# A change to a kernel

A Trainium2 kernel in raw Bass. Each change is traced through the code before it is run; then its result is given, and at the end why.

## The inputs

From the reference program:

~~~python
D_MODEL = 1024
BATCH = 1
SEQ = 128
DEPTH = 2
DEC_BATCH = 1
DEC_SEQ = 128
PAST_LEN = 128
GRID_W = 64
NA_HEADS = 8
NA_HEAD_DIM = 64
NA_WIDTH = NA_HEADS * NA_HEAD_DIM
NA_WIN_ROWS_MAX = 8
NA_WIN_COLS = 16
NA_QBLOCK_COLS = NA_WIN_COLS
NA_KBAND_COLS = 2 * NA_WIN_COLS
ROPE_BASE = 10000.0
CTX_QBLOCK = 128
SSM_HEADS = 8
SSM_HEAD_DIM = 64
SSM_INNER = SSM_HEADS * SSM_HEAD_DIM
SSM_GROUPS = 2
SSM_STATE = 64
SSM_CONV = 3
SSM_CONV_DIM = SSM_INNER + 2 * SSM_GROUPS * SSM_STATE
SSM_CHUNK = 128
GMLP_GROUPS = 4
GMLP_WIDTH = 512
GMLP_CHUNK = 128
GMLP_GROUP_DIM = GMLP_WIDTH // GMLP_GROUPS
N_BRANCHES = 3
MOE_GROUPS = 4
MOE_EXPERTS_PER_GROUP = 8
MOE_EXPERTS = MOE_GROUPS * MOE_EXPERTS_PER_GROUP
MOE_TOP_K = 2
MOE_D_FF = 256
DEEPNORM_ALPHA = (2 * DEPTH) ** 0.25
DEEPNORM_BETA = (8 * DEPTH) ** -0.25
LN_EPS = 1e-5
RMS_EPS = 1e-5
OFF_Q = 0
OFF_K = OFF_Q + NA_WIDTH
OFF_V = OFF_K + NA_WIDTH
OFF_Z = OFF_V + NA_WIDTH
OFF_XBC = OFF_Z + SSM_INNER
~~~

The reference program's inputs, by name, type and shape:

~~~text
x_prompt: float32 [1, 128, 1024]
x_sample: float32 [1, 128, 1024]
cache_k: float32 [1, 2, 8, 128, 64]
cache_v: float32 [1, 2, 8, 128, 64]
state_ssm: float32 [1, 2, 2, 8, 64, 64]
c: float32 [1, 1024]
c_ctx: float32 [1024]
w_ada: float32 [2, 1024, 6144]
b_ada: float32 [2, 6144]
w_in: float32 [2, 1024, 6928]
na_rpb: float32 [2, 8, 15, 31]
ssm_conv_w: float32 [2, 3, 768]
ssm_conv_b: float32 [2, 768]
ssm_a_log: float32 [2, 2, 8]
ssm_dt_bias: float32 [2, 2, 8]
ssm_d: float32 [2, 8]
ssm_norm_g: float32 [2, 512]
gmlp_ln_g: float32 [2, 512]
gmlp_ln_b: float32 [2, 512]
gmlp_ws: float32 [2, 4, 128, 128]
gmlp_bs: float32 [2, 4, 128]
w_branch: float32 [2, 3, 512, 1024]
w_o: float32 [2, 1024, 1024]
ln_g: float32 [2, 2, 1024]
ln_b: float32 [2, 2, 1024]
moe_w_coarse: float32 [2, 1024, 4]
moe_w_fine: float32 [2, 1024, 32]
moe_w1: float32 [2, 32, 1024, 256]
moe_w3: float32 [2, 32, 1024, 256]
moe_w2: float32 [2, 32, 256, 1024]
~~~

## The kernel

This version passes the check below. Parts that the changes do not touch are left out, as marked.

~~~python
from contextlib import ExitStack
import numpy as np
import concourse.bass as bass
from concourse import mybir
F32 = mybir.dt.float32
F32R = mybir.dt.float32r
BF16 = mybir.dt.bfloat16
I32 = mybir.dt.int32
ALU = mybir.AluOpType
ACT = mybir.ActivationFunctionType
X = mybir.AxisListType.X
P = 128
D = 1024
DC = D // P
L = 2
# ... lines 16 to 21 left out
HEADS = 8
HD = 64
NW = HEADS * HD
BC = NW // P
RPB_R, RPB_C = 15, 31
N_ADA = 6
E = 32
EG, EPG = 4, 8
FF = 256
HALF = NW
OFF = dict(q=0, k=512, v=1024, z=1536, xbc=2048, tail=2560, u=2832, gv=3344, gate=3856)
TAIL = 272
SLOTS = 4
PIECE = 2048
GATES = [[("gate", b, n, h) for n in range(2) for h in range(2)] for b in range(3)]
BRANCH = [[("branch", b, n) for n in range(2)] for b in range(3)]
PAIRS = N_ADA // 2
def ada(l, pair, first=0, end=DC):
    return [("ada", l, pair, c) for c in range(first, end)]
def halves(*names):
    return [(w, h) for w in names for h in range(2)]
FILL = halves("z", "xbc", "tail", "u", "gv") + GATES[0][:2]
SCAN_FILL = GATES[2][1:] + GATES[1]
def layer_pieces(l):
# ... lines 46 to 54 stand in the diff
    return out
PIECES = [layer_pieces(l) for l in range(L)]
RAW_KINDS = ("ada", "ws")
SPLIT = [p for p in PIECES[0] if p[0] not in RAW_KINDS]
ORDER = (0, 2, 1)
PARTS = 3
NE = EG * EPG
BODY = [("up", 0, 0), ("up", 0, 1)]
for _e in range(1, NE):
    BODY += [("up", _e, 0), ("up", _e, 1), ("down", _e - 1)]
BODY += [("down", NE - 1)]
for _p in PIECES:
    assert len(_p) % SLOTS == 0 and [p for p in _p if p[0] not in RAW_KINDS] == SPLIT
assert len(BODY) % SLOTS == 0 and len(SPLIT) % PARTS == 0 and len(BODY) % PARTS == 0
ROUNDS = 2
def incs(piece):
    return 32 if piece[0] == "up" else 16
def slot_count(pieces, k):
    return sum(incs(pieces[i]) for i in range(k % SLOTS, k + 1, SLOTS))
LOAD_A = [[slot_count(p, k) for k in range(len(p))] for p in PIECES]
LOAD_B = [slot_count(BODY, k) for k in range(len(BODY))]
FULL_A = [a[-SLOTS:] for a in LOAD_A]
FULL_B = LOAD_B[-SLOTS:]
RAW_AT = [[p.index(key) for key in SPLIT] for p in PIECES]
WIDTH = [{"tail": 4 * TAIL, "router": DC * 36}.get(p[0], PIECE) for p in SPLIT]
# ... lines 80 to 89 left out
N_LOAD = [Loop([FULL_A[l][i] for l in range(L)], FULL_B[i]) for i in range(SLOTS)]
N_SLOT = Loop([len(p) // SLOTS for p in PIECES], len(BODY) // SLOTS)
# ... lines 92 to 95 left out
def make_plan(l):
# ... lines 97 to 99 left out
    def odd(name):
        plan.append((name, side[0][side[1] % len(side[0])]))
        side[1] += 1
# ... lines 103 to 107 left out
    def accumulate(name):
        plan.append((name, ADA_BANK))
    if l == 0:
        accumulate("ada0")
    sides(5, 6, 7)
    odd("adaT0")
    for s in range(2):
        for h in range(2):
            even(f"x1T{s}{h}")
    for w in "qkv":
        for s in range(2):
            even(f"{w}{s}")
    for n in ("ws", "h0", "rows"):
        odd(n)
    for n in ("z0", "z1", "xbc0", "xbc1", "xbc2", "dt", "u0", "u1", "gv0", "gv1"):
        even(n)
    def gates(b):
        for h in range(2):
            for s in range(2):
                even(f"gate{b}{h}{s}")
    def turned(b):
        for s in range(2):
            odd(f"yT{b}{s}") if b == 0 else plan.append((f"yT{b}{s}", (6, 4)[b - 1] + s))
    def branch(b):
        for n in range(2):
            for s in range(2):
# ... lines 134 to 144 stand in the diff
            odd(f"pw{s}{g}")
# ... lines 146 to 152 stand in the diff
    odd("sp0"), odd("sp1")
    odd("ac0"), odd("ac1")
    for s in range(2):
        odd(f"cb{s}0"), odd(f"cb{s}1")
        odd(f"xs{s}")
    odd("bt")
    odd("st0"), odd("st1")
    for n in range(8):
        plan.append((f"seg{n}", 4 + n % 2))
        if n % 4 == 3:
            plan.append((f"y{n // 4}", 6 + n // 4))
# ... lines 164 to 170 stand in the diff
    sides(5, 6, 7)
    for s in range(2):
        for h in range(2):
            odd(f"mT{s}{h}")
# ... lines 175 to 181 stand in the diff
    if l < L - 1:
        accumulate("ada_next")
    for s in range(2):
        for h in range(2):
            odd(f"x2T{s}{h}")
    odd("rt")
    for s in range(2):
        for h in range(2):
            odd(f"x2h{s}{h}")
    odd("rank")
    for s in range(2):
        for h in range(2):
            odd(f"x2l{s}{h}")
    for s in range(2):
        for h in range(2):
            plan.append((f"moe{s}{h}", 2 * s + h))
    for s in range(2):
        for h in range(2):
            plan.append((f"g2_{s}{h}", 4 + 2 * s + h))
    return plan
PLAN = [make_plan(l) for l in range(L)]
USE, USES = [], []
for _plan in PLAN:
    _use, _n = {}, [0] * 8
# ... lines 206 to 262 left out
def hybrid_backbone(nc, A, O):
    with ExitStack() as ctx:
# ... lines 265 to 269 left out
        raw = sb("raw", [P, SLOTS, PIECE])
# ... lines 271 to 274 left out
        cT = sb("cT", [P, DC, 32])
        cs = sb("cs", [P, 2, DC])
        mods = [sb(f"mod{l}", [P, N_ADA, DC, 2]) for l in range(L)]
        badas = [sb(f"bada{l}", [P, N_ADA, DC]) for l in range(L)]
# ... lines 279 to 311 left out
        hTh, hTl, xgh1, xgl1 = region(
            "tokens", 16,
            ("hTh", [P, DC, 2 * P], F32R, 0), ("hTl", [P, DC, 2 * P], F32R, 8),
            ("xgh1", [P, DC, P], F32R, 0), ("xgl1", [P, DC, P], F32R, 8))
        (q, k, v, gate1, z, u, gv, gate, merged,
         x2h, x2l, xgh0, xgl0, ygh, ygl, selg, selT0, selT1, hTTh, hTTl, sil, hid) = region(
# ... lines 318 to 329 left out
            ("xgh0", [P, DC, P], F32R, 16),
            ("xgl0", [P, DC, P], F32R, 20),
# ... lines 332 to 364 left out
        slot_full = [sem(f"slot_full{i}") for i in range(SLOTS)]
        slot_free = [sem(f"slot_free{i}") for i in range(SLOTS)]
# ... lines 367 to 494 left out
        def _(sp):
            def source(l, piece):
                kind = piece[0]
                if kind == "ada":
                    at, pair, c = piece[1:]
                    w = lay(A["w_ada"], at).rearrange("(p c) n -> p c n", c=DC)
                    return w[:, c:c + 1, pair * PIECE:(pair + 1) * PIECE]
                if kind == "ws":
                    return lay(A["gmlp_ws"], l).rearrange("g i j -> i g j")
                w = lay(A["w_in"], l).rearrange("(p c) n -> p c n", c=DC)
# ... lines 505 to 513 left out
                if kind == "wo":
                    w = lay(A["w_o"], l).rearrange("(p c) n -> p c n", c=DC)
                    return w[:, 2 * piece[1]:2 * piece[1] + 2, :]
                return lay(A["router"], l).rearrange("(p c) n -> p c n", c=DC)
            sp.dma_start(cs[:, 0, :], A["c_ctx"].rearrange("(p c) -> p c", c=DC)).then_inc(cond_in, 16)
            sp.dma_start(cs[:, 1, :], A["c"][0].rearrange("(p c) -> p c", c=DC)).then_inc(cond_in, 16)
            for l in range(L):
                for i, piece in enumerate(PIECES[l]):
                    src = source(l, piece)
                    n = src.shape[1] * src.shape[2]
                    dst = raw[:, i % SLOTS, 0:n].rearrange("p (c n) -> p c n", n=src.shape[2])
                    sp.wait_ge(slot_free[i % SLOTS], N_SLOT.mixer(l, i // SLOTS + 1))
                    sp.dma_start(dst, src).then_inc(slot_full[i % SLOTS], 16)
                    if l == 0 and i == SLOTS - 1:
# ... lines 528 to 530 left out
                def load_round(tally, rnd):
                    for i, (kind, e, *h) in enumerate(BODY):
                        s = i % SLOTS
                        sp.wait_ge(slot_free[s], N_SLOT.moe(l, rnd, i // SLOTS + 1))
                        if kind == "up":
                            for n, w in enumerate(("moe_w1", "moe_w3")):
                                src = A[w][l, e].rearrange("(p c) f -> p (c f)", c=DC)
# ... lines 538 to 541 left out
                def loads_used():
                    for s in range(SLOTS):
                        sp.wait_ge(slot_free[s], N_SLOT.moe(l, 1, 1))
# ... lines 545 to 553 left out
        def _(pool):
            pool.sem_inc(stores_done, 1)
            for l in range(L):
                pool.dma_start(badas[l][:, :, :], lay(A["b_ada"], l).rearrange("(s p c) -> p s c", s=N_ADA, c=DC)).then_inc(bada_in, 16)
# ... lines 558 to 604 left out
        @block.tensor
        def _(pe):
            ident = C["ident"]
            owed = []
            def behind(ins):
                if owed:
                    ins.then_inc(owed.pop(), 1)
                assert not owed
                return ins
            def mm(*args, **kw):
                return behind(nc.tensor.matmul(*args, **kw))
            def turn(*args):
                return behind(nc.tensor.transpose(*args))
            def raw_piece(l, key):
                i = PIECES[l].index(key)
                pe.wait_ge(slot_full[i % SLOTS], N_LOAD[i % SLOTS].mixer(l, LOAD_A[l][i]))
                return raw[:, i % SLOTS, :]
            def release_raw(l, key):
                owed.append(slot_free[PIECES[l].index(key) % SLOTS])
            def accumulate(l, name, key):
                c = key[3]
                w = raw_piece(l, key)
                t = bank_free(pe, l, name) if c == 0 else bank[ADA_BANK]
                for j in range(4):
# ... lines 629 to 635 stand in the diff
                rows = ada_row[:, :].rearrange("k (p c) -> k c p", c=DC)
                for c in range(DC):
                    for half in range(2):
                        ins = mm(t[64 * half:64 * half + 64, 4 * c:4 * c + 4], rows[:, c, :], C["pick"][:, 4 * half:4 * half + 4],
                                 start=True, stop=True)
                fills(ins, f"adaT{pair}")
                owed.append(ada_turned)
            def parts(l, key, width):
                i = SPLIT.index(key)
                pe.wait_ge(part_low[i % PARTS], N_PART.mixer(l, i // PARTS + 1))
                n = min(PIECE // width, DC) * width
                return [w[i % PARTS][:, 0:n].rearrange("p (c n) -> p c n", n=width) for w in (wh, wl)]
            def release(key):
                owed.append(part_free[SPLIT.index(key) % PARTS])
            def mm3(out, a, b, start, stop):
                mm(out, a[0], b[0], start=start, stop=False, skip_group_check=True)
                mm(out, a[0], b[1], start=False, stop=False, skip_group_check=True)
                return mm(out, a[1], b[0], start=False, stop=stop, skip_group_check=True)
            def tokens(c, s):
                return [t[:, c, s * P:(s + 1) * P] for t in (hTh, hTl)]
            def turn4(l, name, chunks, rows=P, width=P):
                b = bank_free(pe, l, name)
                if rows != P or width != P:
                    pe.sem_inc(pe_waited, 1)
# ... lines 660 to 662 left out
            def turn_x(l, which):
                for s in range(2):
                    pe.wait_ge(x_ready, 4 * l + 2 * (which == "x2T") + s + 1)
                    xv = x[:, s, :].rearrange("t (p c) -> t c p", c=DC)
# ... lines 667 to 709 left out
            def branch(l, b):
                for n in range(2):
                    w = parts(l, ("branch", b, n), 512)
                    for s in range(2):
                        if n == 0:
                            pe.wait_ge(turned_low, l * 10 + 2 * ORDER.index(b) + s + 1)
# ... lines 716 to 734 left out
            for key in ada(0, 0):
                accumulate(0, "ada0", key)
            pe.wait_ge(once, 48)
            for l in range(L):
                def turn_small():
# ... lines 740 to 742 left out
                    release_raw(l, ("ws",))
# ... lines 744 to 748 left out
                            ins = turn(hb[:, o:o + HD], h0_in[:, r, j].rearrange("p g n -> p (g n)"), ident[0:HD, 0:HD])
                    fills(ins, "h0")
                    turn4(l, "rows", [rows_in[:, :]], rows=28)
                turn_mod(l, 0)
                turn_x(l, "x1T")
                pe.wait_ge(hT_ready, 4 * l + 1)
                for key in "qkv":
                    simple(l, key)
                turn_small()
                def fill(key):
                    if key[0] == "gate":
                        gate_part(l, *key[1:])
                    elif key[0] == "xbc":
                        channels(l, key, key[1], ("xbc0", "xbc1"), 512, ((0, 128), (256, 384)))
                    elif key[0] == "tail":
                        channels(l, key, key[1], ("xbc2",), TAIL, ((0, 128),), extra="dt")
                    else:
                        project_half(l, key, key[1], [f"{key[0]}0", f"{key[0]}1"])
                pe.wait_ge(qv_act, 3 * l + 3)
                pe.wait_ge(qk_dve, 3 * l + 3)
                for i, (s, g) in enumerate(UNITS):
                    heads = range(4 * g, 4 * g + 4)
                    turn4(l, f"qT{s}{g}", [q[:, s, h * HD:(h + 1) * HD] for h in heads], width=HD)
                    turn4(l, f"kT{s}{g}", [k[:, s, h * HD:(h + 1) * HD] for h in heads], width=HD)
# ... lines 773 to 779 stand in the diff
                        for h in range(4):
# ... lines 781 to 792 stand in the diff
                        hh = 4 * g + h
                        ins = mm(t[:, h * HD:(h + 1) * HD], pT[:, 0, h, :], v[:, s, hh * HD:(hh + 1) * HD],
                                 start=True, stop=not s)
                        if s:
# ... lines 797 to 803 stand in the diff
                pe.wait_ge(ws_ready, l + 1)
                pe.wait_ge(gvn, l + 1)
                for s in range(2):
                    t = bank_free(pe, l, f"sp{s}")
                    for g in range(4):
                        ins = mm(t[:, g * P:(g + 1) * P], wsT[:, g, :], gv[:, s, g * P:(g + 1) * P], start=True, stop=True)
                    fills(ins, f"sp{s}")
                pe.wait_ge(dtA_ready, l + 1)
                for s in range(2):
                    t = bank_free(pe, l, f"ac{s}")
                    for i, m in enumerate(("upto", "since", "after", "before")):
                        r = i % 2
                        ins = mm(t[:, 8 * i:8 * i + 8], C[m], dtx[:, 9, s, 8 * r:8 * r + 8], start=True, stop=True)
                    fills(ins, f"ac{s}")
                pe.wait_ge(xbc_ready, 3 * l + 3)
                for s in range(2):
                    for g in range(2):
                        t = bank_free(pe, l, f"cb{s}{g}")
                        r = slice(g * HD, (g + 1) * HD)
                        ins = mm(t[:, 0:P], xbc[r, 4, s * P:(s + 1) * P], xbc[r, 5, s * P:(s + 1) * P], start=True, stop=True)
                        fills(ins, f"cb{s}{g}")
                    turn4(l, f"xs{s}", [xbc[:, m, s * P:(s + 1) * P] for m in range(4)])
                turn4(l, "bt", [xbc[:, 4, 0:P]])
                fill(GATES[2][0])
# ... lines 828 to 835 left out
                for n in range(9):
# ... lines 837 to 841 left out
                            ins = mm(t[:, i * P:(i + 1) * P], dtx[:, 9, s, 8 * r + h:8 * r + h + 1].to_broadcast([P, P]),
                                     C["upto" if r == 0 else "since"], start=True, stop=True)
                        fills(ins, f"seg{n}")
                    if 1 <= n < 8:
                        fill(SCAN_FILL[n - 1])
                    if n >= 1:
                        m = n - 1
                        s, j = m // 4, m % 4
                        if m == 0:
                            pe.wait_ge(xs_ready, 2 * l + 2)
                            pe.wait_ge(h0_ready, l + 1)
                        if j == 0:
                            yb = bank_free(pe, l, f"y{s}")
                        pe.wait_ge(W_ready, 8 * l + m + 1)
                        for i in range(4):
                            h, r = 2 * j + i // 2, i % 2
                            o = yb[:, h * HD:(h + 1) * HD]
                            ins = mm(o, W[:, m % 2, i, :], xs[:, s, h * HD:(h + 1) * HD], start=r == 0, stop=r == 1 and not s)
                            if s:
                                gp = slice((h // 4) * HD, (h // 4 + 1) * HD)
                                ins = mm(o, ctS[gp, m % 2, i, :], h0T[gp, r, h % 4, :], start=False, stop=r == 1)
                        if j == 3:
                            fills(ins, f"y{s}")
                            owed.append(y_sem)
# ... lines 866 to 880 stand in the diff
                    for h in range(2):
                        turn4(l, f"mT{s}{h}", [mv[:, 4 * h + i, :] for i in range(4)])
                residual_rows(l, 2, "g1_")
                for s in range(2):
                    for h in range(2):
                        bank_free(pe, l, f"wo{s}{h}")
                pe.wait_ge(turned_low, l * 10 + 10)
                for i in range(4):
                    w = parts(l, ("wo", i), 1024)
                    for s in range(2):
                        for h in range(2):
                            for c in range(2):
                                ins = mm3(bank[2 * s + h][:, :], tokens(2 * i + c, s),
                                          [p[:, c, h * 512:(h + 1) * 512] for p in w], i == 0 and c == 0, i == 3 and c == 1)
# ... lines 895 to 902 stand in the diff
                turn_x(l, "x2T")
                if l < L - 1:
                    for c in range(4, DC):
                        accumulate(l, "ada_next", ("ada", l + 1, 0, c))
                pe.wait_ge(zero_ready, l + 1)
                zeros = tmp[:, 0:256].bitcast(BF16)
                for s in range(2):
                    for h in range(2):
                        t = bank_free(pe, l, f"moe{s}{h}")
                        mm(t[:, :], zeros[:, 0:P], zeros, start=True, stop=False, skip_group_check=True)
                w = parts(l, ("router",), 36)[0]
                both = wh[SPLIT.index(("router",)) % PARTS][:, 0:2 * DC * 36].rearrange("p (a c n) -> p c a n", a=2, c=DC)
                t = bank_free(pe, l, "rt")
                for s in range(2):
                    pe.wait_ge(hT_ready, 4 * l + 3 + s)
                    for c in range(DC):
                        high, low = tokens(c, s)
                        mm(t[:, s * 72:s * 72 + 72].rearrange("p (a n) -> p a n", a=2), high, both[:, c], start=c == 0, stop=False,
                           skip_group_check=True)
                        ins = mm(t[:, s * 72:s * 72 + 36], low, w[:, c, :], start=False, stop=c == DC - 1, skip_group_check=True)
                fills(ins, "rt")
                release(("router",))
                def turn_back(which, src):
                    for s in range(2):
# ... lines 927 to 961 left out
                def one_round(tally, rnd):
                    def body_parts(key):
                        i = BODY.index(key)
                        pe.wait_ge(part_low[i % PARTS], N_PART.moe(l, rnd, i // PARTS + 1))
                        return [w[i % PARTS] for w in (wh, wl)]
                    def hand_back(key):
                        freed = part_free[BODY.index(key) % PARTS]
# ... lines 969 to 1034 left out
        def _(act):
# ... lines 1036 to 1038 left out
            def take_row(l, pair, name):
                t = bank_full(act, l, name)
                at, k = (l + 1, 0) if name == "ada_next" else (l, pair)
                if PAIRS * at + k:
                    act.wait_ge(ada_turned, PAIRS * at + k)
                frees(A_(ada_row[:, :], t[:, :], ACT.Copy), name)
                act.drain().then_inc(ada_rows, 1)
            take_row(0, 0, "ada0")
            for l in range(L):
                mod = mods[l]
                def convert_to(i):
                    while cut[0] <= i:
                        j = cut[0]
                        r, c = RAW_AT[l][j] % SLOTS, j % PARTS
# ... lines 1053 to 1057 left out
                def ahead(key):
                    convert_to(min(SPLIT.index(key) + PARTS - 1, len(SPLIT) - 1))
                cut = [0]
                def modulate(sec, which, n):
# ... lines 1062 to 1073 left out
                    for s in range(2):
                        if s:
                            act.wait_ge(hT_full, 2 * l + n + 1)
                        A_(hTh[:, :, s * P:(s + 1) * P], merged[:, s, :].rearrange("p (c t) -> p c t", c=DC),
# ... lines 1078 to 1105 left out
                def branch_turned(b):
                    if b:
                        bank_full(act, l, f"br{ORDER[ORDER.index(b) - 1]}11")
                    for s in range(2):
                        t = bank_full(act, l, f"yT{b}{s}")
                        A_(yTh[:, :, s * P:(s + 1) * P], t[:, :].rearrange("p (c t) -> p c t", c=BC),
                           ACT.Copy).then_inc(turned_high, 1)
                def filled(n):
                    if n == 1:
                        for s in range(2):
                            take(f"z{s}", z[:, s, :], ACT.Silu, z_ready)
                    if n in (3, 5):
                        for m in ((0, 1) if n == 3 else (2,)):
                            act.wait_ge(conv_done, 3 * l + m + 1)
                            A_(xbc[:, 2 * m:2 * m + 2, :], xbc[:, 2 * m:2 * m + 2, :], ACT.Silu).then_inc(xbc_ready, 1)
                    if n == 6:
                        act.wait_ge(dt_in, l + 1)
                        A_(dtx[:, 2], dtx[:, 1], ACT.Exp, scale=-1.0)
                        A_(hrow[:, 16:32], hrow[:, 16:32], ACT.Exp)
                        act.drain()
                        A_(dtx[:, 3], dtx[:, 2], ACT.Ln, bias=1.0).then_inc(dt_ln, 1)
                    if n == 7:
                        for s in range(2):
                            take(f"u{s}", u[:, s, :], ACT.Gelu, gelu_u)
                    if n == 9:
                        for s in range(2):
                            take(f"gv{s}", gv[:, s, :], ACT.Gelu, gelu_v)
                    if n == 11:
# ... lines 1134 to 1139 stand in the diff
                    A_(S[:, :, 0:w], S[:, :, 0:w], ACT.Exp, scale=HD ** -0.5)
                    act.drain().then_inc(prob, 1)
                    ahead(FILL[3 * i + 1])
                    filled(3 * i)
                    filled(3 * i + 1)
                    for n, name in enumerate([f"pw{s}{g}"] + ([f"pc{g}"] if s else [])):
                        t = bank_full(act, l, name)
                        frees(A_(pT[:, n], t[:, :].rearrange("p (h t) -> p h t", h=4), ACT.Copy), name)
                    act.drain().then_inc(pT_ready, 1)
# ... lines 1149 to 1155 stand in the diff
                square_root(0)
                ahead(("branch", 0, 0))
                ahead(("branch", 0, 1))
                act.wait_ge(rem_ready, l + 1)
                A_(acs[:, 0, 16:32], acs[:, 0, 16:32], ACT.Exp).then_inc(rem_exp, 1)
                for s in range(2):
                    take(f"xs{s}", xs[:, s, :], ACT.Copy, xs_ready)
                ahead(GATES[2][0])
                for r in range(2):
                    if r == 0:
                        act.wait_ge(stores_done, l + 1)
                    t = bank_full(act, l, f"st{r}")
                    frees(A_(stout[:, r, :, :], t[0:HD, :].rearrange("p (h n) -> p h n", h=HEADS), ACT.Copy), f"st{r}")
                    act.drain().then_inc(st_ready, 1)
                for n in range(8):
                    if n >= 4:
                        t = bank_full(act, l, f"seg{n}")
                        if n >= 5:
                            act.wait_ge(ct_done, 4 * l + n - 4)
                        A_(eb[:, :, :], t[:, :].rearrange("p (i t) -> p i t", i=4), ACT.Exp)
                        act.drain().then_inc(eb_exp, 1)
                    act.wait_ge(seg_in, 8 * l + n + 1)
                    A_(seg[:, n % 2], seg[:, n % 2], ACT.Exp)
                    act.drain().then_inc(seg_exp, 1)
                    if n:
                        ahead(SCAN_FILL[n - 1])
                    if n in (2, 4, 6):
                        gate_take(*((2, 0), (2, 1), (1, 0))[n // 2 - 1])
                gate_take(1, 1)
                branch_turned(2)
                ahead(("branch", 2, 0))
# ... lines 1187 to 1193 stand in the diff
                        A_(hTh[:, 4 * h:4 * h + 4, s * P:(s + 1) * P], t[:, :].rearrange("p (c t) -> p c t", c=4),
                           ACT.Copy).then_inc(turned_high, 1)
                ahead(("wo", 3))
                square_root(2)
                modulate(3, "x2T", 1)
                if l < L - 1:
                    take_row(l, 0, "ada_next")
                for n in range(2):
                    act.wait_ge(rt_in, 2 * l + n + 1)
                    w = rtr[:, :, 0:4] if n == 0 else rtr[:, :, 40:41]
                    A_(w, w, ACT.Exp).then_inc(rt_exp, 1)
                    if n == 0:
                        for s in range(2):
                            for h in range(2):
                                name = f"x2h{s}{h}"
                                t = bank_full(act, l, name)
                                frees(A_(x2h[:, s, h * 512:(h + 1) * 512], t[:, :], ACT.Copy), name)
                                act.drain().then_inc(x2_ready, 1)
                def one_round(tally, rnd):
                    def piece(j):
                        if j < len(BODY):
                            r, c = j % SLOTS, j % PARTS
                            act.wait_ge(slot_full[r], N_LOAD[r].moe(l, rnd, LOAD_B[j]))
                            act.wait_ge(part_free[c], N_PART.moe(l, rnd, j // PARTS + 1))
# ... lines 1218 to 1259 left out
        def _(dve):
# ... lines 1261 to 1264 left out
            for s in free + slot_free:
# ... lines 1266 to 1297 left out
            def modulation(l, pair):
                if PAIRS * l + pair == 0:
                    dve.wait_ge(bada_in, 16 * L)
                t = bank_full(dve, l, f"adaT{pair}")
                frees(tt(mods[l][:, 2 * pair:2 * pair + 2].rearrange("p a c s -> p c a s"),
                         t[:, 0:4 * DC].rearrange("p (c a s) -> p c a s", a=2, s=2),
                         bc(badas[l][:, 2 * pair:2 * pair + 2].rearrange("p a c -> p c a"), 3, 2), ALU.add), f"adaT{pair}")
                if pair != 1:
                    sec = 1 if pair == 0 else 4
                    drain()
                    V.tensor_scalar(mods[l][:, sec], mods[l][:, sec], 1.0, None, ALU.add)
                drain().then_inc(mod_ready, 1)
            for l in range(L):
                mod = mods[l]
                def convert_to(i):
                    while cut[0] <= i:
                        j = cut[0]
                        r, c = RAW_AT[l][j] % SLOTS, j % PARTS
# ... lines 1316 to 1319 left out
                        drain().then_inc(slot_free[r], 1)
                        cut[0] += 1
                def ahead(key):
                    convert_to(min(SPLIT.index(key) + PARTS - 1, len(SPLIT) - 1))
                cut = [0]
                def modulate(sec, which, n):
# ... lines 1326 to 1333 left out
                    for s in range(2):
                        dve.wait_ge(hT_high, 4 * l + 2 * n + s + 1)
                        tt(hTl[:, :, s * P:(s + 1) * P], merged[:, s, :].rearrange("p (c t) -> p c t", c=DC),
# ... lines 1337 to 1343 left out
                def branch_turned(b):
                    for s in range(2):
                        cols_ = slice(s * P, (s + 1) * P)
                        turned(2 * ORDER.index(b) + s, f"yT{b}{s}", yTh[:, :, cols_], yTl[:, :, cols_])
                def residual_rows(which):
                    for s in range(2):
                        for h in range(2):
                            t = bank_full(dve, l, f"{which}{s}{h}")
                            gs = gate[:, s, :].rearrange("t (p c) -> t c p", c=DC)[:, 4 * h:4 * h + 4, :]
# ... lines 1353 to 1376 left out
                modulation(l, 0)
# ... lines 1378 to 1451 left out
                        convolve(1)
                    if n == 5:
                        convolve(2)
                        step_in()
                    if n == 10:
                        steps()
                def merge(b):
                    dve.wait_ge(gate_ready, l * 12 + 4 * ORDER.index(b) + 4)
                    gates_ = gate1 if b == 1 else gate
                    for h in range(2):
                        hs = slice(h * 512, (h + 1) * 512)
                        for s in range(2):
                            t = bank_full(dve, l, f"br{b}{h}{s}")
                            out = merged[:, s, hs] if b == 0 else tmp[:, s * 512:(s + 1) * 512]
                            frees(tt(out, t[:, :], gates_[:, s, hs], ALU.mult), f"br{b}{h}{s}")
                        if b:
                            drain()
                            tt(merged[:, :, hs], merged[:, :, hs], tmp[:, :].rearrange("t (s n) -> t s n", s=2), ALU.add)
                            drain()
                    drain().then_inc(merge_done, 1)
                ahead(FILL[0])
                for i, (s, g) in enumerate(UNITS):
                    for dst, name in [(qT, f"qT{s}{g}"), (kT, f"kT{s}{g}")] + ([(cTk, f"cT{g}")] if s else []):
                        t = bank_full(dve, l, name)
# ... lines 1476 to 1481 stand in the diff
                    if i:
                        bank_full(dve, l, f"pc{g - 1}" if s and g else f"pw{0}{1}" if s else "pw00")
                    if s:
                        w = 2 * P
                        V.scalar_tensor_tensor(out=S[:, :, P:2 * P], in0=bias[:, 4 * g:4 * g + 4, :], scalar=HD ** 0.5,
                                               in1=bc(C["window"], 1, 4), op0=ALU.mult, op1=ALU.add)
                        drain()
                        frees(tt(S[:, :, 0:P], t3, S[:, :, P:2 * P], ALU.add), f"sw{s}{g}")
                        drain()
                        t = bank_full(dve, l, f"sc{g}")
                        frees(V.tensor_copy(S[:, :, P:2 * P], t[:, :].rearrange("t (h k) -> t h k", h=4)), f"sc{g}")
                        drain()
                        V.tensor_reduce(small[:, 20:24], S[:, :, :], X, ALU.max)
                        drain()
                        tt(S[:, :, :], S[:, :, :], bc(small[:, 20:24], 2, w), ALU.subtract)
                    else:
                        V.tensor_reduce(small[:, 20:24], t3, X, ALU.max)
                        drain()
                        frees(tt(S[:, :, 0:P], t3, bc(small[:, 20:24], 2, w), ALU.subtract), f"sw{s}{g}")
                    drain().then_inc(smax, 1)
                    filled(3 * i)
                    ahead(FILL[3 * i + 1])
                    dve.wait_ge(prob, l * 4 + i + 1)
                    V.tensor_reduce(small[:, 24:28], S[:, :, 0:w], X, ALU.add)
                    drain()
                    V.reciprocal(small[:, 28:32], small[:, 24:28])
                    drain()
                    filled(3 * i + 1)
                    ahead(FILL[3 * i + 2])
                    t = bank_full(dve, l, f"o{s}{g}")
                    frees(tt(q[:, s, g * 256:(g + 1) * 256].rearrange("t (h d) -> t h d", h=4),
                             t[:, 0:256].rearrange("t (h d) -> t h d", h=4), bc(small[:, 28:32], 2, HD), ALU.mult), f"o{s}{g}")
                    if i == 3:
# ... lines 1515 to 1521 stand in the diff
                ahead(("branch", 0, 0))
                ahead(("branch", 0, 1))
                merge(0)
                dve.wait_ge(gelu_u, 2 * l + 2)
                for s in range(2):
                    t = bank_full(dve, l, f"sp{s}")
                    for g in range(4):
                        gs = slice(g * P, (g + 1) * P)
                        ins = V.scalar_tensor_tensor(out=u[:, s, gs], in0=t[:, gs], scalar=cols[:, 24 + g:25 + g],
                                                     in1=u[:, s, gs], op0=ALU.add, op1=ALU.mult)
                    frees(ins, f"sp{s}")
                drain().then_inc(y_ready[2], 1)
                for s in range(2):
                    t = bank_full(dve, l, f"ac{s}")
                    frees(V.tensor_copy(acs[:, s, :], t[:, 0:32]), f"ac{s}")
                drain().then_inc(rem_ready, 1)
                def cb_of(s):
                    for g in range(2):
                        t = bank_full(dve, l, f"cb{s}{g}")
                        frees(V.tensor_copy(cbraw[:, s, g, :], t[:, 0:P]), f"cb{s}{g}")
                cbraw = ropet[:, :].rearrange("p (s g t) -> p s g t", s=2, g=2)
                for s in range(2):
                    cb_of(s)
                t = bank_full(dve, l, "bt")
# ... lines 1546 to 1600 left out
                    t = bank_full(dve, l, f"y{s}")
                    frees(tt(y, t[:, :], y, ALU.add), f"y{s}")
                    drain()
                    tt(z[:, s, :], y, z[:, s, :], ALU.mult)
                    drain()
                    tt(tmp[:, NW:D], z[:, s, :], z[:, s, :], ALU.mult)
                    drain()
                    V.tensor_reduce(small[:, s:s + 1], tmp[:, NW:D], X, ALU.add)
                    drain()
                V.tensor_scalar(small[:, 2:4], small[:, 0:2], 1.0 / NW, None, ALU.mult)
                drain()
                inverse_root(l, 1, small[:, 2:4])
                for s in range(2):
                    V.scalar_tensor_tensor(out=z[:, s, :], in0=z[:, s, :], scalar=root[:, s:s + 1], in1=rows3[:, 2, :],
                                           op0=ALU.mult, op1=ALU.mult)
                drain().then_inc(y_ready[1], 1)
                branch_turned(1)
                merge(2)
                ahead(("branch", 1, 0))
                merge(1)
                ahead(("branch", 1, 1))
                for s in range(2):
                    for h in range(2):
                        part = (slice(None), slice(4 * h, 4 * h + 4), slice(s * P, (s + 1) * P))
# ... lines 1625 to 1631 stand in the diff
                drain().then_inc(zero_ready, 1)
                modulate(3, "x2T", 1)
                t = bank_full(dve, l, "rt")
                t4 = t[:, 0:144].rearrange("p (s a n) -> p s a n", s=2, a=2)
                V.tensor_copy(lg[:, :, :], t4[:, :, 0, :])
                drain()
                frees(tt(lg[:, :, :], lg[:, :, :], t4[:, :, 1, :], ALU.add), "rt")
                drain()
                def r_(a, b):
                    return rtr[:, :, a:b]
                V.tensor_reduce(r_(4, 5), lg[:, :, 0:4], X, ALU.max)
                drain()
                tt(r_(0, 4), lg[:, :, 0:4], r_(4, 5).to_broadcast([P, 2, 4]), ALU.subtract)
                tt(r_(8, 12), lg[:, :, 0:4], r_(4, 5).to_broadcast([P, 2, 4]), ALU.is_equal)
                drain().then_inc(rt_in, 1)
                def first(a, n, rev, m):
                    tt(r_(a, a + n), r_(a, a + n), bc(C[rev], 1, 2), ALU.mult)
                    drain()
                    V.tensor_reduce(r_(m, m + 1), r_(a, a + n), X, ALU.max)
                    drain()
                    tt(r_(a, a + n), r_(a, a + n), r_(m, m + 1).to_broadcast([P, 2, n]), ALU.is_equal)
                    drain()
                first(8, 4, "rev4", 5)
                dve.sem_inc(onehot_ready, 1)
# ... lines 1656 to 1703 left out
                def one_round(tally, rnd):
                    def piece(j):
                        if j < len(BODY):
                            r, c = j % SLOTS, j % PARTS
                            dve.wait_ge(part_high[c], N_PART.moe(l, rnd, j // PARTS + 1))
                            tally(tt(wl[c][:, :], raw[:, r, :], wh[c][:, :].bitcast(F32), ALU.subtract), part_low[c])
                            tally(drain(), slot_free[r])
# ... lines 1711 to 1786 left out
    arrays, ins, outs = {}, {}, {}
    for name, w in a.items():
        arrays[f"in_{name}"] = w
        ins[name] = nc.dram_tensor(f"in_{name}", w.shape, _mybir.dt.from_np(w.dtype), kind="ExternalInput").ap()
# ... lines 1791 to 1795 left out
~~~

## The check

Each version is built for the chip and then run in the instruction-level simulator with its race detector on. The run must end, and the outputs must be finite and agree with the reference within bounds. A version can fail by a data race, a semaphore race, a deadlock, NaN or inf, wrong values, a read of memory that it has not written, or a refusal by the build. The simulator fills memory that was never written with NaN and refuses most reads of bytes that still belong to an earlier tile.

## Change 1, to the kernel above

~~~diff
--- before.py
+++ after.py
@@ -46,9 +46,10 @@
     out = ada(0, 0) if l == 0 else []
     out += halves("q", "k", "v") + [("ws",)]
     for i in range(4):
-        out += [FILL[3 * i]] + ada(l, 1, 2 * i, 2 * i + 1) + [FILL[3 * i + 1]] + ada(l, 1, 2 * i + 1, 2 * i + 2) + [FILL[3 * i + 2]]
+        a = ada(l, 1 + i // 2, 4 * (i % 2), 4 * (i % 2) + 4)
+        out += [FILL[3 * i]] + a[:1] + [FILL[3 * i + 1]] + a[1:3] + [FILL[3 * i + 2]] + a[3:]
     out += GATES[0][2:] + BRANCH[0] + GATES[2] + GATES[1]
-    out += BRANCH[2] + ada(l, 2, 0, 3) + BRANCH[1] + ada(l, 2, 3, 8)
+    out += BRANCH[2] + BRANCH[1]
     out += [("wo", c) for c in range(4)] + [("router",)]
     if l < L - 1:
         out += ada(l + 1, 0)
@@ -134,11 +135,14 @@
                 even(f"br{b}{n}{s}")
     gates(0)
     accumulate("ada1")
+    accumulate("ada2")
     for s in range(2):
         for g in range(2):
             odd(f"qT{s}{g}"), odd(f"kT{s}{g}")
             if s:
                 odd(f"cT{g}")
+            if s and g == 0:
+                odd("adaT1")
             odd(f"sw{s}{g}")
             if s:
                 odd(f"sc{g}")
@@ -146,7 +150,7 @@
             if s:
                 odd(f"pc{g}")
             odd(f"o{s}{g}")
-    odd("adaT1")
+    odd("adaT2")
     sides(4, 5, 6, 7)
     turned(0)
     branch(0)
@@ -164,7 +168,6 @@
     gates(2)
     gates(1)
     turned(2)
-    accumulate("ada2")
     branch(2)
     turned(1)
     branch(1)
@@ -175,7 +178,6 @@
     for s in range(2):
         for h in range(2):
             odd(f"g1_{s}{h}")
-    odd("adaT2")
     for s in range(2):
         for h in range(2):
             plan.append((f"wo{s}{h}", 2 * s + h))
@@ -629,7 +631,9 @@
                     ins = mm(t[32 * j:32 * j + 32, :], cT[:, c, :], w[:, j * 512:(j + 1) * 512], start=c == 0, stop=c == DC - 1)
                 if c == DC - 1:
                     fills(ins, name)
-                release_raw(l, key)
+                    release_raw(l, key)
+                else:
+                    ins.then_inc(slot_free[PIECES[l].index(key) % SLOTS], 1)
             def turn_mod(l, pair):
                 pe.wait_ge(ada_rows, PAIRS * l + pair + 1)
                 t = bank_free(pe, l, f"adaT{pair}")
@@ -773,7 +777,10 @@
                     if s:
                         turn4(l, f"cT{g}", [kctx[:, h, :] for h in heads], width=HD)
                     fill(FILL[3 * i])
-                    accumulate(l, "ada1", ("ada", l, 1, 2 * i))
+                    pair, c = 1 + i // 2, 4 * (i % 2)
+                    accumulate(l, f"ada{pair}", ("ada", l, pair, c))
+                    if i == 2:
+                        turn_mod(l, 1)
                     pe.wait_ge(qkT_dve, l * 10 + QKT[i])
                     for name, keys in [(f"sw{s}{g}", kT)] + ([(f"sc{g}", cTk)] if s else []):
                         t = bank_free(pe, l, name)
@@ -781,12 +788,14 @@
                             ins = mm(t[:, h * P:(h + 1) * P], qT[:, h, :], keys[:, h, :], start=True, stop=True)
                         fills(ins, name)
                     fill(FILL[3 * i + 1])
-                    accumulate(l, "ada1", ("ada", l, 1, 2 * i + 1))
+                    for n in range(1, 3):
+                        accumulate(l, f"ada{pair}", ("ada", l, pair, c + n))
                     pe.wait_ge(prob, l * 4 + i + 1)
                     turn4(l, f"pw{s}{g}", [S[:, h, 0:P] for h in range(4)])
                     if s:
                         turn4(l, f"pc{g}", [S[:, h, P:2 * P] for h in range(4)])
                     fill(FILL[3 * i + 2])
+                    accumulate(l, f"ada{pair}", ("ada", l, pair, c + 3))
                     pe.wait_ge(pT_ready, l * 4 + i + 1)
                     t = bank_free(pe, l, f"o{s}{g}")
                     for h in range(4):
@@ -797,7 +806,7 @@
                             ins = mm(t[:, h * HD:(h + 1) * HD], pT[:, 1, h, :], vctx[:, hh, :], start=False, stop=True)
                     fills(ins, f"o{s}{g}")
                 fill(("gate", 0, 1, 0))
-                turn_mod(l, 1)
+                turn_mod(l, 2)
                 branch_rows(l, 0, q)
                 fill(("gate", 0, 1, 1))
                 branch(l, 0)
@@ -866,15 +875,9 @@
                         else:
                             ins.then_inc(y_sem, 1)
                 branch_rows(l, 2, u)
-                for c in range(3):
-                    accumulate(l, "ada2", ("ada", l, 2, c))
                 branch(l, 2)
-                for c in range(3, 6):
-                    accumulate(l, "ada2", ("ada", l, 2, c))
                 branch_rows(l, 1, z)
                 branch(l, 1)
-                for c in range(6, DC):
-                    accumulate(l, "ada2", ("ada", l, 2, c))
                 pe.wait_ge(merge_done, 3 * l + 3)
                 for s in range(2):
                     mv = merged[:, s, :].rearrange("t (p c) -> t c p", c=DC)
@@ -895,8 +898,6 @@
                             if i == 3:
                                 fills(ins, f"wo{s}{h}")
                     release(("wo", i))
-                    if i == 0:
-                        turn_mod(l, 2)
                 if l < L - 1:
                     for c in range(4):
                         accumulate(l, "ada_next", ("ada", l + 1, 0, c))
@@ -1134,6 +1135,8 @@
                         gate_take(0, 0)
                 ahead(FILL[0])
                 for i, (s, g) in enumerate(UNITS):
+                    if i == 2:
+                        take_row(l, 1, "ada1")
                     ahead(FILL[3 * i])
                     act.wait_ge(smax, l * 4 + i + 1)
                     w = 2 * P if s else P
@@ -1149,7 +1152,7 @@
                     ahead(FILL[3 * i + 2])
                     filled(3 * i + 2)
                 ahead(("gate", 0, 1, 0))
-                take_row(l, 1, "ada1")
+                take_row(l, 2, "ada2")
                 branch_turned(0)
                 ahead(("gate", 0, 1, 1))
                 gate_take(0, 1)
@@ -1187,7 +1190,6 @@
                 square_root(1)
                 branch_turned(1)
                 ahead(("branch", 1, 1))
-                take_row(l, 2, "ada2")
                 for s in range(2):
                     for h in range(2):
                         t = bank_full(act, l, f"mT{s}{h}")
@@ -1476,6 +1478,8 @@
                         frees(V.tensor_copy(dst[:, :, :], t[0:HD, :].rearrange("p (h t) -> p h t", h=4)), name)
                         drain().then_inc(qkT_dve, 1)
                     ahead(FILL[3 * i])
+                    if i == 2:
+                        modulation(l, 1)
                     w = P
                     t = bank_full(dve, l, f"sw{s}{g}")
                     t3 = t[:, :].rearrange("t (h k) -> t h k", h=4)
@@ -1515,7 +1519,7 @@
                         drain().then_inc(y_ready[0], 1)
                     filled(3 * i + 2)
                 ahead(("gate", 0, 1, 0))
-                modulation(l, 1)
+                modulation(l, 2)
                 branch_turned(0)
                 ahead(("gate", 0, 1, 1))
                 gv_norm()
@@ -1625,7 +1629,6 @@
                         turned(6 + 2 * s + h, f"mT{s}{h}", hTh[part], hTl[part])
                 residual_rows("g1_")
                 ahead(("wo", 3))
-                modulation(l, 2)
                 residual("wo", 0)
                 dve.sem_inc(ln_used, 1)
                 V.memset(tmp[:, 0:512], 0.0)
~~~

### Trace

1. The hunks, in order.
- `layer_pieces`: each of the four units now carries 4 `ada` pieces (pair 1 for i = 0, 1; pair 2 for i = 2, 3). They leave the tail of the list. This touches the `raw` slots, `slot_full` and `slot_free`.
- `make_plan`: `ada2` follows `ada1` on `ADA_BANK`. `adaT1` goes before `sw10`, and `adaT2` takes the old place of `adaT1`. Their old entries go.
- PE `accumulate`: for c < 7 the release is attached to the fourth matmul; for c = 7 it stays in `owed`.
- PE units: 1 + 2 + 1 accumulations, with `turn_mod(l, 1)` at i == 2 and `turn_mod(l, 2)` after the loop. The later blocks go.
- ACT: `take_row(l, 1)` at the top of unit 2, `take_row(l, 2)` after the loop.
- DVE: `modulation(l, 1)` in unit 2, `modulation(l, 2)` after the loop.

2. Piece counts. A layer keeps 16 `ada` pieces for pairs 1 and 2, so `len(_p) % SLOTS == 0` is unaffected. `SPLIT` filters `ada` out and is unchanged, and `RAW_AT` and `LOAD_A` are rebuilt from the list. Unit i with base b holds: b FILL[3i], b+1 a0, b+2 FILL[3i+1], b+3 a1, b+4 a2, b+5 FILL[3i+2], b+6 a3. For l = 0, b = 15 in unit 0; for l = 1, b = 7. The PE uses a0 after the first fill, a1 and a2 after the second, a3 after the third. With `pair, c = 1 + i // 2, 4 * (i % 2)` the keys are (1, 0..3), (1, 4..7), (2, 0..3), (2, 4..7). They agree with the list.

3. Can unit 0 deadlock? `ahead(FILL[0])` on ACT and DVE converts as far as FILL[2], now at b+5, whose slot is that of b+1, a0. DVE runs this before its first qT copy, so a0 must be freed without any later DVE step. PE goes `turn4` qT00, kT00, `fill(FILL[0])`, then a0.
The waits `qv_act` and `qk_dve` must already be met before DVE's first qT copy, since between `ahead(FILL[0])` and that copy DVE does nothing else. The same argument covers the earlier tenants of the qT and kT banks. FILL[0] is converted before FILL[2] in the same loop. So PE reaches a0.
Its release is `ins.then_inc(slot_free[...], 1)` on a0's own fourth matmul. Had it stayed in `owed`, it would ride on the `sw` matmul, behind `qkT_dve`, which DVE raises only after `ahead(FILL[0])`. The new attachment closes that cycle.

4. The other loads of a unit:
- b+3 needs b-1: `ws` in unit 0 (released in `turn_small`), otherwise the last a3.
- b+4 needs FILL[3i] converted, which its fill already required.
- b+5 needs a0; b+6 needs FILL[3i+1] converted.
- b+7, the next unit's first fill, needs a1.

ACT's `ahead(FILL[3i+1])` asks for b+7 after `prob`; PE runs a1 before `pe.wait_ge(prob, ...)`. For i = 0, 1, 2 `ahead(FILL[3i+2])` asks for b+9, which needs b+5 converted, and b+8 needs a2; in unit 3 it asks only for b+8. All are behind work PE does without waiting for that request.

5. Is the c = 7 release, still owed, late enough to hang? In unit 1 it rides on the first `o` matmul, after `pT_ready`. ACT before `pT_ready` needs at most FILL[6] at b+7, which depends on a1 and not a3. In unit 3 the same count gives GATES[0][2], again a1. The piece that needs a3's slot is b+10, asked for after `pT_ready`. Closed.

6. Does any instruction take two increments, or `owed` hold two? In `accumulate`, j = 0 pops the pending entry and j = 3 takes either `slot_free` or `fills`. `turn_mod` in unit 2 starts with `owed` empty, since a0 popped the fill's release; its `ada_turned` goes to the first `sw` matmul. After unit 3, the first `o` matmul pops `slot_free`; `fill` then adds one entry, and `turn_mod(l, 2)` pops it. The assertion holds.

7. Is the raw slot free when the increment lands? The Trainium skill's TensorE page says that matmuls start and complete in program order, so the fourth's completion covers the first three reads of `w`. The reload waits for that count. DVE and PE both raise `slot_free`, but each piece must be released before its slot loads again, so the increments of one slot follow one another.

8. `ADA_BANK`. `ada2` starts at c = 0 in unit 2 and calls `bank_free`, needing `ada1` freed by `take_row(l, 1, "ada1")`. ACT does that at the top of unit 2, before `ahead(FILL[6])`, whose FILL[8] needs a0 of `ada2`. In the reverse order this would be a cycle; as written it is not. `ada1` became full at c = 7 in unit 1. ACT's prior `filled(5)` waits for `conv_done`, which DVE raises in unit 1. The Trainium skill's PSUM page warns that a first matmul clears the bits of its bank and quadrants; here that first matmul comes only after the copy of `ada1` released the bank.

9. `ada_row` is one buffer. `take_row(l, 1)` waits `ada_turned` >= 3l+1, from `turn_mod(l, 0)`. `take_row(l, 2)` waits 3l+2, the entry that rides on `sw10`, behind every read in `turn_mod(l, 1)`. `ada_next` waits 3l+3. PE waits `ada_rows` 3l+2 and 3l+3 in the same order. The allocation of `ada_row` is left out; the row of `ada_next` lives through the MoE rounds, and nothing printed makes it share bytes.

10. Banks of the new turn. In unit 2 PE goes qT, kT, cT, adaT1, sw, sc, pw, pc, o, as in the plan. On three rotating banks adaT1 waits for qT, sw for kT, sc for cT, pw for adaT1, pc for sw, o for sc. DVE copies qT, kT and cT, runs `ahead(FILL[6])`, frees adaT1 in `modulation(l, 1)`, then takes sw. `ahead(FILL[6])` needs only a0, which precedes `turn_mod` on PE. No cycle.

11. Readers of `mods`. Pairs still arrive in order 0, 1, 2 and write separate sections of `mods[l]`, so a wait on `mod_ready` is met sooner but not by another pair. DVE also loses the drains of `modulation(l, 2)` before `residual("wo", 0)`. `ahead(("wo", 3))` sits between: `ahead(("branch", 1, 1))` reached only wo1, so it converts wo2, wo3 and the router, each ending in `drain().then_inc(slot_free[r], 1)`. The order after `residual_rows` is kept.

12. The tail. BRANCH[2], BRANCH[1] and `wo` are now adjacent, and each load waits only for the piece four back, already converted. `y_sem` was popped by `branch_rows(l, 2, u)` before the removed accumulations and still is.

13. Weighing. No fault survives. The riskiest point is a0's slot in unit 0, closed by the direct `then_inc`; next is the `ada2` start, closed by `take_row(l, 1, "ada1")` preceding `ahead`. Residual doubt lies in left-out lines such as the helpers and allocations. The forecast is a pass.

Verdict before the run: it passes the check (chance of passing: 88 in 100).

### Result

The version passed the check. It also gave the right result on a Trainium2 chip.

## Why change 1 passed

A near version deadlocked:

~~~text
DeadlockException: Deadlock detected!
simulate(): machine quiescent with 6 timeline(s) still parked — deadlock:
  Core 0: ACT waits for SP, SP waits for PE, PE waits for DVE, DVE waits for ACT.
  The program has branches, so an instruction said to be still to come may never run.
  Core 0: ACT is stuck at I-12022 (EventSemaphore, just before kernel.py:1055): slot_full0 (Sem100) is 80 and must be >= 96. SP I-141 (DMACopy, kernel.py:528) would add 16, but SP is stuck at it; 188 more instructions would add to it.
[cut]
~~~

From that version to this one:

~~~diff
--- before.py
+++ after.py
@@ -632,5 +632,7 @@
                 if c == DC - 1:
                     fills(ins, name)
-                release_raw(l, key)
+                    release_raw(l, key)
+                else:
+                    ins.then_inc(slot_free[PIECES[l].index(key) % SLOTS], 1)
             def turn_mod(l, pair):
                 pe.wait_ge(ada_rows, PAIRS * l + pair + 1)
~~~

The easiest place to break is the first `ada` piece of unit 0, layer 0. The list puts `FILL[0]` at index 15, this piece at 16 and `FILL[2]` at 20, so the last two share slot 0. `ahead(FILL[0])` makes ACT and DVE convert as far as `FILL[2]` before DVE copies the first qT. The slot must therefore be freed without any later DVE step.

`ins.then_inc(slot_free[...], 1)` on the piece's own fourth matmul does that. With `release_raw` for every c, as in the near version, the release waits in `owed` for PE's next matmul. That is `sw00`, behind `pe.wait_ge(qkT_dve, ...)`.

The message fits: ACT sees `slot_full0` at 80 and needs 96. Index 20 is the sixth piece in slot 0, and 6 × 16 = 96; five loads have landed. SP waits for PE, PE for DVE, DVE for ACT. That the blocked load is `FILL[2]` follows from this count; the message does not name the piece.

In the kernel before the change, `FILL[2]` stood four after `FILL[0]`, whose conversion freed the slot. The c = 7 release may stay in `owed`: before `pT_ready` no conversion needs a load into its slot. The deciding rule comes from the code: a slot's release must not sit behind a wait that needs that slot's next load.

The trace in hindsight. The forecast was right. Step 3 decided it: it named the piece, the `FILL[2]` slot and the cycle through `qkT_dve` that the near version's message shows, and the line that closes it. Step 10's bank count and step 11's conversion count recompute as written. Step 9 left the allocation of `ada_row` open, and step 12 took the body of `branch_rows` on trust because it is left out. The pass finds no conflict at either in the simulator, and the chip run gave the right result. Step 6 also rests partly on the left-out `fills`.

To carry over. When prefetched pieces are reordered in a slot ring, find for each moved piece the load that reuses its slot, and check that the release does not ride on an instruction behind a wait which needs that load.
